# A change to a kernel

A Trainium2 kernel in raw Bass. Each change is traced through the code before it is run; then its result is given, and at the end why.

## The inputs

From the reference program:

~~~python
D_MODEL = 1024
BATCH = 1
SEQ = 512
DEPTH = 2
HG_HEADS = 4
HG_DIM = 128
HG_WIDTH = HG_HEADS * HG_DIM
HG_CHUNK = 64
NSA_HEADS = 8
NSA_KV_HEADS = 2
NSA_GROUP = NSA_HEADS // NSA_KV_HEADS
NSA_DIM = 64
NSA_WIDTH = NSA_HEADS * NSA_DIM
NSA_KV_WIDTH = NSA_KV_HEADS * NSA_DIM
CMP_LEN = 32
CMP_STRIDE = 16
CMP_HIDDEN = 256
SLC_LEN = 64
SLC_TOP = 16
SLC_QBLOCK = 32
WINDOW = 512
SWA_QBLOCK = 128
N_BRANCH = 3
MIX_WIDTH = HG_WIDTH + NSA_WIDTH
D_FF = ((8 * D_MODEL + 3 * 256 - 1) // (3 * 256)) * 256
ROPE_THETA = 10000.0
RMS_EPS = 1e-6
NEG = -1e30
FORCED_SCORE = 1e9
IN_SPLITS = (HG_WIDTH, HG_WIDTH, HG_WIDTH, HG_WIDTH, NSA_WIDTH,
             NSA_KV_WIDTH, NSA_KV_WIDTH, NSA_KV_WIDTH, NSA_KV_WIDTH, NSA_KV_WIDTH, NSA_KV_WIDTH,
             NSA_HEADS * N_BRANCH)
IN_WIDTH = sum(IN_SPLITS)
IN_SPLIT_POINTS = tuple(int(v) for v in np.cumsum(IN_SPLITS)[:-1])
DEPTH_2 = 1
HEAD_DIM = 64
FOX_HEADS = 8
FOX_WIDTH = FOX_HEADS * HEAD_DIM
DIFF_HEADS = 4
def setup_inputs(seed=0):
    out = dict(first_inputs(seed))
    for name, value in second_inputs(seed + 1).items():
        if name != "x":
            out[name + "_2"] = value
    return out
def setup_inputs(seed=0):
    import zlib
    import numpy as np
    out = dict(_drawn_inputs(seed))
    spreads = {}
    factors = {'hg_lb_logits': 5.621,
     'q_gain': 4.261,
     'k_gain': 4.115,
     'cmp_pe_k': 3.168,
     'g_mix_2': 3.455,
     'b_fgate_2': 4.58,
     'lambda_q2_2': 3.255,
     'lambda_k2_2': 8.0,
     'g_diff_sub_2': 7.875,
     'g_cross_2': 8.0,
     'g_mem_2': 8.0,
     'g_ffn_2': 2.915,
     'b_group_2': 8.0,
     'b_expert_2': 8.0,
     'g_final_2': 2.757}
    for name, (base, spread) in spreads.items():
        noise = np.random.default_rng([zlib.crc32(name.encode()), seed]).standard_normal(out[name].shape)
        drawn = base * np.exp(spread * noise) if base else spread * noise
        out[name] = __import__('jax').numpy.asarray(drawn.astype(out[name].dtype))
    for name, factor in factors.items():
        out[name] = (out[name] * factor).astype(out[name].dtype)
    return out
~~~

## The kernel

This version passes the check below. Parts that the changes do not touch are left out, as marked.

~~~python
from contextlib import ExitStack
import numpy as np
import concourse.bass as bass
from concourse import mybir
F32 = mybir.dt.float32
F32R = mybir.dt.float32r
BF16 = mybir.dt.bfloat16
I32 = mybir.dt.int32
ALU = mybir.AluOpType
ACT = mybir.ActivationFunctionType
AX = mybir.AxisListType
P = 128
T = 512
D = 1024
KO = D // P
QT = T // P
# ... lines 17 to 20 left out
FFC = FF // P
RING = 4
MEM = 256
NEXP = 32
TB = 64
OVER = 15
# ... lines 27 to 41 left out
ARENA = 20480
# ... lines 43 to 46 left out
OVB = OVER + 1
NBLK = NEXP + OVB + 2
EMPTY = 8192.0
SPLIT_D = 2
# ... lines 51 to 54 left out
EV = dict(
# ... lines 56 to 71 left out
    silu=FFC, act=FFC, scaled=2 * FFC, sqadd=1,
# ... lines 73 to 75 left out
def build(nc, ring_w, xT_in, cols_in, misc_in, tabs_in, masks_in, par_in, sel_in, pos_in, memT_in, gfin_in,
          w_gate, w_up, w_down, hm_dram, y_dram, out):
    ctx = ExitStack()
    with ctx:
        def sb(name, shape, dt=F32):
            return ctx.enter_context(nc.sbuf_tensor(name, shape, dt))
        PS = ctx.enter_context(nc.psum_tensor("PS", [P, 8, 512], F32))
# ... lines 83 to 112 left out
        arena = sb("arena", [P, ARENA])
        def at_(off, *shape):
            n = int(np.prod(shape))
            assert off + n <= ARENA, (off, n)
            v = arena[:, off:off + n]
            if len(shape) == 2:
                v = v.rearrange("p (a b) -> p a b", b=shape[1])
            elif len(shape) == 3:
                v = v.rearrange("p (a b c) -> p a b c", b=shape[1], c=shape[2])
            elif len(shape) == 4:
                v = v.rearrange("p (a b c d) -> p a b c d", b=shape[1], c=shape[2], d=shape[3])
            return v
# ... lines 125 to 130 left out
        AT = at_(13824, 16, P)
        qr = at_(15872, 4, T)
        kr = at_(17920, 2, T)
        Vn = at_(18944, 4, 256)
        VC = at_(19968, 2, 4, 64)
        E = at_(0, LEVELS, T)
        craw = at_(18944, 2, T)
        keT = at_(7680, 3, 4, P)
        Sst = at_(7680 + 1536, 4, P)
# ... lines 140 to 144 left out
        act = at_(0, FFC, T)
        sq8 = at_(7168, KO, T)
        fq, fk, fv = at_(0, 4, T), at_(2048, 4, T), at_(4096, 4, T)
        dq, dk, dv = at_(6144, 4, T), at_(8192, 4, T), at_(10240, 4, T)
        sga = at_(12288, 16, T)
        memn = at_(12288, KO, MEM)
        merged = sga[:, 0:8, :]
        LOADED = dict(G=8192, U=12288, D=16384)
        HIGH = dict(G=arena_r[:, 0:4096], U=arena_r[:, 4096:8192], D=xl[:, :, :].rearrange("p a b -> p (a b)"))
        def loaded(w, k):
            return arena[:, LOADED[w] + 1024 * k:LOADED[w] + 1024 * k + 1024]
        def high(w, k):
            return HIGH[w][:, 1024 * k:1024 * k + 1024]
        def low(w, k):
            return arena_r[:, LOADED[w] + 1024 * k:LOADED[w] + 1024 * k + 1024]
        yg = [at_(1024 * i, D) for i in range(2 * QT)]
        xtok = ring
        xflat = xT[:, :, :].rearrange("p a b -> p (a b)")
        xg = (xflat[:, 0:D], xflat[:, D:2 * D])
        ysb = (xflat[:, 2 * D:3 * D], xflat[:, 3 * D:4 * D])
        xgT = [xh[:, 2 * u:2 * u + 2, :].rearrange("p a b -> p (a b)").rearrange("p (a b) -> p a b", b=P)
               for u in range(2)]
        turned = PS[:, 0:2, :].rearrange("p c (a b) -> p (c a) b", b=P)
# ... lines 168 to 173 stand in the diff
        ekb = sb("ekb", [P, 4, T])
        ebuf, kdb = ekb[:, 0:2, :], ekb[:, 2:4, :]
        ebl = sb("ebl", [P, 4, 4])
        gmask = maskb[:, K_GRAM:K_GRAM + 8 * P]
        one = sb("one", [P, 1])
        gtmp = sb("gtmp", [P, 8 * P])
# ... lines 180 to 215 left out
        small = sb("small", [P, 16])
        cqT = gtmp[:, :].rearrange("p (a b) -> p a b", b=T)
        coT = tabs[:, :].rearrange("p (a b) -> p a b", b=T)
        gfin = ekb[:, 0:2, :].rearrange("p a b -> p (a b)")
# ... lines 220 to 232 left out
        tabx, taby = hid_i[0:TB, 0:NBLK, :], hid_i[0:TB, NBLK:2 * NBLK, :]
        fold = hidf[:, 2 * NBLK:2 * NBLK + TB]
        ovi = sb("ovi", [P, 24], I32)
        Ab = hidf[:, 2 * NBLK + TB:2 * NBLK + 2 * TB].bitcast(BF16).rearrange("p (q e) -> p q e", e=NEXP)
        sq2b = sq2[:, :, :].rearrange("p a b -> p (a b)").bitcast(BF16)
        rankoh = sq2b[:, 0:8 * TB].rearrange("p (j s) -> p j s", s=TB)
        blkoh = sq2b[:, 8 * TB:8 * TB + 24 * NBLK].rearrange("p (j c b) -> p j c b", c=3, b=NBLK)
        reach = ftmp[:, 0, 0:8 * (NBLK + 1)].rearrange("p (j b) -> p j b", b=NBLK + 1)
        inblk = ftmp[:, 1, 0:8 * NBLK].rearrange("p (j b) -> p j b", b=NBLK)
        hsilu = ftmp[:, 0, :]
        MS = {k: ctx.enter_context(nc.semaphore("m_" + k)) for k in (
            "go", "gx", "gy", "lgT", "lgs", "tr", "te", "hd", "lg", "rq", "rp", "A", "rk", "ro", "oh",
            "tb", "ti", "xt", "xea", "xev", "gc", "uc", "gu", "sl", "hm", "he", "hl", "yea", "yev", "gf", "fa", "fs",
            "ff",
            "useG", "useU", "useD", "highG", "highU", "highD", "lowG", "lowU", "lowD")}
        MS.update({k: [ctx.enter_context(nc.semaphore(f"m_{k}{u}")) for u in range(n)]
                   for k, n in (("xg", 2), ("wG", 2), ("wU", 2), ("wD", 2), ("yd", 2), ("yg", QT))})
        def lin(i, u, mult=1, c=0):
            v = i * (2 * mult) + (u * mult + c)
            return max(v, 0) if isinstance(v, int) else v
        def dma_of(i, u):
            v = (i + u // 2) * 16 + 16
            return max(v, 0) if isinstance(v, int) else v
        def blocks(eng, body, first, end):
            body(first // 2, 0, False, True)
            body(first // 2, 1, True, True)
            with eng.Fori(first // 2 + 1, end // 2 - 1) as i:
                body(i, 0, True, True)
                body(i, 1, True, True)
            body(end // 2 - 1, 0, True, True)
            body(end // 2 - 1, 1, True, False)
# ... lines 264 to 267 left out
        def nsa_items():
            items = []
            for qt in range(QT):
                q = slice(qt * P, qt * P + P)
                cmp, full = [], ([], [])
                for g in range(2):
                    half = slice(64 * g, 64 * g + 64)
# ... lines 275 to 290 left out
                for j, part in enumerate((full[0], cmp, full[1])):
                    part[0]["first"] = max(3 * (qt - 1) + j + 1, 0) if qt else 0
                    part[-1]["last"] = qt, j
# ... lines 294 to 300 left out
        def causal_item(kind, qt, q, kk, pv, L, extra=()):
# ... lines 302 to 373 left out
        LAG_T, LAG_V = 3, 4
# ... lines 375 to 389 left out
        done = slice(0, (QT - 1) * P)
# ... lines 391 to 394 left out
        def _(sp):
            sp.dma_start(xT[:, :, :], xT_in.rearrange("c p t -> p c t")).then_inc(s_in, 16)
            sp.dma_start(mats[:, :], tabs_in[:, 2 * T:2 * T + 5 * P + 1]).then_inc(s_in, 16)
            sp.dma_start(cols[:, :, :], cols_in).then_inc(s_in, 16)
            sp.dma_start(misc_all[:, :, :], misc_in).then_inc(s_in, 16)
            def load_tiles(first, end):
                with sp.Fori(first // RING, end // RING) as i:
                    for s in range(RING):
                        sp.wait_ge(sems["tile"], i * RING + (s + 1))
                        sp.dma_start(ring[:, s, :], ring_w[i * RING + s]).then_inc(slot[s], 16)
            load_tiles(0, RING)
            sp.dma_start(tabs[:, :], tabs_in[:, 0:2 * T]).then_inc(s_tab, 16)
            sp.dma_start(maskb[:, :].bitcast(mybir.dt.uint16), masks_in).then_inc(s_tab, 16)
            load_tiles(RING, PARAMS2_AT)
            sp.dma_start(par[:, 0:M_END], par_in).then_inc(sems["b_in"], 16)
            sp.dma_start(gtmp[:, 0:T].bitcast(I32), pos_in).then_inc(sems["b_in"], 16)
            sp.dma_start(memn[:, :, :], memT_in).then_inc(sems["b_in"], 16)
            load_tiles(PARAMS2_AT, NTILES)
            sp.wait_ge(sems["xs"], nth("xs", DEPTH, 8))
            def load(w, i, u, e):
                for h in range(2):
                    sp.wait_ge(MS["use" + w], lin(i, u, 2, h - 1))
# ... lines 417 to 422 stand in the diff
                    if prev != "first":
                        load("D", i, u - 1, expert(-1))
                if next_:
                    load("G", i, u + 1, expert(1))
            def first_loads(i, e):
                for w in "GUD":
                    load(w, i, 0, e)
            first_loads(0, 0)
            feed(0, 0, lambda d: d, False, True)
            feed(0, 1, lambda d: 1 + d, "first", True)
            with sp.Fori(1, NEXP // 2 - 1) as i:
                for u in range(2):
                    feed(i, u, lambda d: i * 2 + (u + d), True, True)
# ... lines 436 to 450 stand in the diff
            sp.wait_ge(MS["yd"][1], dma_of(NEXP // 2 - 1, 1))
            for qt in range(QT):
                for k in range(2):
                    sp.dma_start(yg[2 * qt + k], y_dram[k, qt]).then_inc(MS["yg"][qt], 16)
            for qt in range(QT):
                sp.wait_ge(MS["ff"], qt + 1)
                sp.dma_start(out[qt], yg[2 * qt]).then_inc(s_out, 16)
            sp.wait_ge(s_out, 16 * QT)
        @block.gpsimd
        def _(pool):
            def split(base, t):
# ... lines 462 to 467 left out
                nc.gpsimd.tensor_tensor(wlo[:, t % RING, :], ring[:, t % RING, :], whi[:, t % 2, :], ALU.subtract
# ... lines 469 to 507 left out
            def gather(i, u):
                pool.wait_ge(MS["xt"], lin(i, u, 1, -1))
                pool.sem_inc(MS["go"], 1)
                nc.gpsimd.tensor_copy(idxi[0:TB, u % 2:u % 2 + 1], tabx[:, i * 2 + u, :]).then_inc(MS["gx"], 1)
                pool.wait_ge(MS["gx"], lin(i, u, 1, 1))
                pool.sem_inc(MS["go"], 1)
# ... lines 514 to 525 stand in the diff
                    ).then_inc(MS["yd"][u % 2], 16)
            pool.wait_ge(MS["hd"], 16 * QT)
            pool.wait_ge(MS["ti"], 1)
            gather(0, 0)
            gather(0, 1)
            def moe_g(i, u, prev, next_):
                gather(i, u + 2)
# ... lines 533 to 544 stand in the diff
        def _(act_e):
            def ln_exp_tables():
                if tables["set"] != "ln exp":
                    act_e.preload_act_table_set("natural_log_exp_and_others")
                tables["set"] = "ln exp"
            tables = {"set": None}
            def norm_rstd(l, n, hn, m, src=xT, w=T, bank=0):
                ln_exp_tables()
# ... lines 553 to 560 left out
                nc.scalar.activation(lnb[:, 0:w], PS[:, bank, 0:w], ACT.Ln, bias=eps[:, 0:1]).then_inc(a_ch, 1)
                act_e.wait_ge(a_ch, a_step())
                nc.scalar.activation(rstd[:, 0:w], lnb[:, 0:w], ACT.Exp, scale=-0.5).then_inc(sems["rstd"], 1)
                if m is not None:
                    for c in range(KO):
                        act_e.wait_ge(sems["xr"], nth("xr", l, 8 * m + c + 1))
                        nc.scalar.activation(xh[:, c, :], xr[:, c, :], ACT.Identity).then_inc(sems["xh"], 1)
            def late_norm(l):
                ln_exp_tables()
                for c in range(KO):
                    act_e.wait_ge(sems["h"], nth("h", l, c + 1))
                    nc.scalar.activation(xh[:, c, :], xT[:, c, :], ACT.Identity, scale=lcol[:, C_FFN + c:C_FFN + c + 1]
# ... lines 573 to 608 left out
            def step(l, kind, i):
# ... lines 610 to 632 left out
                elif kind == "hi" and i == 3:
                    act_e.wait_ge(sems["tile"], nth("tile", l, T_HI + 4))
                    for st in range(4):
                        nc.scalar.activation(Vh[:, st, :], PS[:, 2 + st, :], ACT.Identity).then_inc(sems["vh"], 1)
# ... lines 637 to 660 left out
                elif kind == "gatet":
                    act_e.wait_ge(sems["gatet"], nth("gatet", l, 1))
                    nc.scalar.activation(gates[:, :, :], PS[:, 0, :].rearrange("p (a b) -> p a b", b=P)[:, :, 0:24],
                                         ACT.Identity).then_inc(sems["gates"], 1)
# ... lines 665 to 690 left out
                elif kind == "ket":
                    act_e.wait_ge(sems["ket"], nth("ket", l, i + 1))
                    nc.scalar.activation(keT[:, i, :, :], PS[:, 5 - i % 2, :].rearrange("p (a b) -> p a b", b=P),
                                         ACT.Identity).then_inc(sems["kec"], 1)
                elif kind == "state":
                    act_e.wait_ge(sems["osum"], nth("osum", l, i + 1))
                    nc.scalar.activation(mixT[:, 0:4, i * P:(i + 1) * P],
                                         PS[:, 6 + i % 2, :].rearrange("p (a b) -> p a b", b=P),
                                         ACT.Identity).then_inc(sems["oc"], 1)
# ... lines 700 to 714 left out
                elif kind == "wh":
                    for k in range(4):
                        act_e.wait_ge(sems["hn"], nth("hn", l, k + 1))
                        nc.scalar.activation(woh[k], mixT[:, k, :], ACT.Identity).then_inc(sems["wh"], 1)
                elif kind == "attention":
                    attend(l, NSA)
                elif kind == "ffn":
                    def body(j):
                        for u in range(2):
                            act_e.wait_ge(sems["scaled"], l * (2 * FFC) + j * 4 + (2 * u + 1))
                            act_e.wait_ge(sems["act"], l * FFC + j * 2 + (u + 1))
                            nc.scalar.activation(sq2[:, u, :], ftmp[:, u, :], ACT.Silu).then_inc(sems["silu"], 1)
# ... lines 727 to 729 left out
            def step2(kind, i):
# ... lines 731 to 737 left out
                elif kind == "lam":
                    act_e.wait_ge(sems["dve_once"], ONCE["lam"])
                    nc.scalar.activation(small[:, 0:2], small[:, 0:2], ACT.Exp).then_inc(sems["act_once"], 1)
# ... lines 741 to 767 left out
                elif kind == "tok":
# ... lines 769 to 772 left out
                    for st in range(n):
                        nc.scalar.activation(buf[:, st, :], PS[:, 2 + st, 0:w], ACT.Identity).then_inc(sems[sem], 1)
# ... lines 775 to 777 left out
                elif kind == "selr":
                    act_e.wait_ge(sems["sel"], 16)
                    nc.scalar.activation(sel_r, sel, ACT.Identity).then_inc(sems["act_once"], 1)
# ... lines 781 to 791 left out
            def gate_evac(l, n):
                i = 18 + n // 4
                act_e.wait_ge(sems["tile"], nth("tile", l, tile2_of(i) + 1))
                nc.scalar.activation(sga[:, i - 18, :], PS[:, 2, :], ACT.Identity).then_inc(sems["evac"], 1)
            def attend(l, items):
                ln_exp_tables()
                for s in range(len(items) + 5):
                    if items is BL2:
# ... lines 800 to 802 left out
                        for c in late_chunks(items[s] if s < len(items) else None):
# ... lines 804 to 806 left out
                            nc.scalar.activation(xh[:, c, done], y_mix[c], ACT.Identity).then_inc(sems["yh"], 1)
                    last = items[s - LAG_V - 1] if 0 <= s - LAG_V - 1 < len(items) else None
                    if items is BL2 and last and "last" in last:
                        act_e.wait_ge(sems["ms"], nth("ms", 0, last["last"] + 1))
# ... lines 811 to 845 left out
            ln_exp_tables()
# ... lines 847 to 850 left out
            def highs(w, i, u, quarters=range(4)):
                for k in quarters:
                    act_e.wait_ge(MS["w" + w][k // 2], lin(i, u, 16, 16))
                    nc.scalar.activation(high(w, k), loaded(w, k), ACT.Identity).then_inc(MS["high" + w], 1)
            highs("G", 0, 0)
            act_e.wait_ge(MS["lgT"], 1)
            nc.scalar.activation(lnb[0:36, :], PS[0:36, 0, :], ACT.Identity).then_inc(MS["lgs"], 1)
            for g in range(16):
# ... lines 859 to 861 left out
                nc.scalar.activation(dst, PS[:, 4 + g % 4, :], ACT.Identity).then_inc(MS["te"], 1)
# ... lines 863 to 866 left out
            act_e.dma_start(gfin, gfin_in).then_inc(MS["gf"], 16)
# ... lines 868 to 871 left out
            def xgt_a(i, u):
                act_e.wait_ge(MS["xt"], lin(i, u, 1, 1))
                act_e.wait_ge(MS["useU"], lin(i, u, 2, -2))
                nc.scalar.activation(xgT[u % 2][:, :, 0:TB], turned[:, :, 0:TB], ACT.Identity).then_inc(MS["xea"], 1)
            def copy_g(i, u):
                act_e.wait_ge(MS["useG"], lin(i, u, 2, 2))
                nc.scalar.activation(gsb, PS[:, 2, :], ACT.Identity).then_inc(MS["gc"], 1)
            def copy_u(i, u):
                act_e.wait_ge(MS["useU"], lin(i, u, 2, 2))
                nc.scalar.activation(usb, PS[:, 3, :], ACT.Identity).then_inc(MS["uc"], 1)
            def silu(i, u):
# ... lines 883 to 896 stand in the diff
                    silu(i, u - 1)
                highs("U", i, u, range(2))
                if prev:
                    h_high(i, u - 1)
                highs("U", i, u, range(2, 4))
                if prev:
                    highs("D", i, u - 1, range(SPLIT_D))
                copy_g(i, u)
                if next_:
                    highs("G", i, u + 1, range(2))
# ... lines 907 to 926 stand in the diff
                                ).then_inc(a_ch, 1)
                act_e.wait_ge(a_ch, a_step())
                nc.scalar.activation(small[:, 4 + qt:5 + qt], small[:, qt:qt + 1], ACT.Ln, scale=1.0 / D,
                                           bias=eps[:, 0:1]).then_inc(a_ch, 1)
                act_e.wait_ge(a_ch, a_step())
                nc.scalar.activation(small[:, 8 + qt:9 + qt], small[:, 4 + qt:5 + qt], ACT.Exp, scale=-0.5
                                     ).then_inc(MS["fs"], 1)
        @block.vector
        def _(v):
# ... lines 936 to 939 left out
            def low_parts(l, m):
                for c in range(KO):
                    v.wait_ge(sems["xh"], nth("xh", l, 8 * m + c + 1))
                    nc.vector.tensor_tensor(xl[:, c, :], xr[:, c, :], xh[:, c, :], ALU.subtract
                                            ).then_inc(sems["xn"], 1)
            def stream(l, k, tile, value, buf=None):
# ... lines 946 to 949 left out
                nc.vector.tensor_tensor(xs[:, buf, 1, :], value, xs[:, buf, 0, :], ALU.subtract
                                        ).then_inc(sems["xs"], 1)
            def step(l, kind, i):
# ... lines 953 to 1111 left out
                elif kind == "ffn":
                    with v.Fori(0, FFC // 2) as j:
                        v.wait_ge(sems["rstd"], nth("rstd", l, 2))
                        for u in range(2):
                            v.wait_ge(sems["tile"], l * T_LAYER + j * 4 + (T_FFI + 2 * u + 1 + RING))
                            nc.vector.tensor_tensor(ftmp[:, u, :], PS[:, 2 * u, :], rstd, ALU.mult
                                                    ).then_inc(sems["scaled"], 1)
                            v.wait_ge(sems["tile"], l * T_LAYER + j * 4 + (T_FFI + 2 * u + 2 + RING))
                            nc.vector.tensor_tensor(gtmp[:, T * u:T * u + T], PS[:, 2 * u + 1, :], rstd, ALU.mult
                                                    ).then_inc(sems["scaled"], 1)
                            v.wait_ge(sems["scaled"], l * (2 * FFC) + j * 4 + (2 * u + 2))
                            v.wait_ge(sems["silu"], l * FFC + j * 2 + (u + 1))
# ... lines 1124 to 1134 left out
            def step2(kind, i):
# ... lines 1136 to 1179 left out
                elif kind == "lam":
# ... lines 1181 to 1184 left out
                    nc.vector.tensor_reduce(small[:, 0:2], lnl[:, :, :], AX.X, ALU.add).then_inc(sems["dve_once"], 1)
                    v.wait_ge(sems["act_once"], ONCE["lams"])
                    nc.vector.tensor_tensor(small[:, 2:3], small[:, 0:1], small[:, 1:2], ALU.subtract).then_inc(v_ch, 1)
                    v.wait_ge(v_ch, v_step())
                    nc.vector.tensor_scalar(small[:, 3:4], small[:, 2:3], 0.8 - 0.6, None, ALU.add).then_inc(v_ch, 1)
                    v.wait_ge(v_ch, v_step())
                elif kind == "flog":
# ... lines 1192 to 1196 left out
                    nc.vector.tensor_tensor(lnb[0:8, :], lnb[0:8, :], qg[0:8, 1, :], ALU.subtract).then_inc(v_ch, 1)
# ... lines 1198 to 1244 left out
            def block2_combine(l, qt):
                nc.vector.reciprocal(Rc[:, 0:16], Lt[:, qt % 2, 0:16]).then_inc(v_ch, 1)
                v.wait_ge(v_ch, v_step())
                nc.vector.tensor_scalar(Rc[:, 12:16], Rc[:, 12:16], small[:, 3:4], None, ALU.mult).then_inc(v_ch, 1)
# ... lines 1249 to 1260 left out
                nc.vector.tensor_tensor(oa[:, 0, :], oa[:, 0, :], oa[:, 1, :], ALU.subtract).then_inc(v_ch, 1)
# ... lines 1262 to 1264 left out
                nc.vector.tensor_reduce(small[:, 4:8], by_head(oa[:, 1, :], P), AX.X, ALU.add).then_inc(sems["ms"], 1)
# ... lines 1266 to 1280 left out
            def residual(l, n, last_tile, late=None):
                def low(c):
                    v.wait_ge(sems["xh"], nth("xh", l, late[0] + c + 1))
                    nc.vector.scalar_tensor_tensor(out=xl[:, c, :], in0=xT[:, c, :], scalar=late[1][:, c:c + 1],
                                                   in1=xh[:, c, :], op0=ALU.mult, op1=ALU.subtract
                                                   ).then_inc(sems["xn"], 1)
# ... lines 1287 to 1297 left out
            def nsa_combine(l, last):
                qt, part = last
                b, bank = ((1, 5), (0, 7), (2, 6))[part]
# ... lines 1301 to 1320 left out
            def add_part(l, c, bank):
# ... lines 1322 to 1325 left out
                nc.vector.tensor_tensor(xT[:, c, :], xT[:, c, :], PS[:, bank, :], ALU.add).then_inc(sems["wadd"], 1)
# ... lines 1327 to 1402 left out
            def small_parts(value, n):
                nc.vector.tensor_copy(wsm[:, 0, 0:n], value).then_inc(v_ch, 1)
                v.wait_ge(v_ch, v_step())
                nc.vector.tensor_tensor(wsm[:, 1, 0:n], value, wsm[:, 0, 0:n], ALU.subtract).then_inc(v_ch, 1)
# ... lines 1407 to 1445 left out
            tt, ts, red = nc.vector.tensor_tensor, nc.vector.tensor_scalar, nc.vector.tensor_reduce
# ... lines 1447 to 1455 left out
            def lows(w, i, u, quarters=range(4), each=4):
                for k in quarters:
                    v.wait_ge(MS["high" + w], lin(i, u, each, k + 1))
                    tt(low(w, k), loaded(w, k), high(w, k), ALU.subtract).then_inc(MS["low" + w], 1)
# ... lines 1460 to 1467 left out
            tt(ge, g4, gm.unsqueeze(2).broadcast_to([P, 4, 4]), ALU.subtract).then_inc(MS["rq"], 1)
# ... lines 1469 to 1472 left out
            tt(pri, g4, gm.unsqueeze(2).broadcast_to([P, 4, 4]), ALU.is_equal).then_inc(v_ch, 1)
            v.wait_ge(v_ch, v_step())
            tt(pri, pri, desc[:, 0:4].unsqueeze(1).broadcast_to([P, 4, 4]), ALU.mult).then_inc(v_ch, 1)
# ... lines 1476 to 1478 left out
            tt(goh, pri, prm.unsqueeze(2).broadcast_to([P, 4, 4]), ALU.is_equal).then_inc(v_ch, 1)
# ... lines 1480 to 1491 left out
            def first_best(vmax, oh):
                red(vmax, em[:, :, :], AX.X, ALU.max).then_inc(v_ch, 1)
                v.wait_ge(v_ch, v_step())
                tt(tmpe[:, :, :], em[:, :, :], bc(vmax), ALU.is_equal).then_inc(v_ch, 1)
                v.wait_ge(v_ch, v_step())
                tt(tmpe[:, :, :], tmpe[:, :, :], row(desc), ALU.mult).then_inc(v_ch, 1)
# ... lines 1498 to 1500 left out
                tt(oh[:, :, :], tmpe[:, :, :], bc(prm), ALU.is_equal).then_inc(v_ch, 1)
# ... lines 1502 to 1507 left out
            tt(Ab[:, :, :], oh1[:, :, :], oh2[:, :, :], ALU.add).then_inc(MS["A"], 1)
            tt(dd, v2, v1, ALU.subtract).then_inc(MS["rq"], 1)
# ... lines 1510 to 1518 left out
            tt(wts[:, 0, :], prm, gs, ALU.mult).then_inc(v_ch, 1)
            v.wait_ge(v_ch, v_step())
            tt(wts[:, 1, :], wts[:, 0, :], e1, ALU.mult).then_inc(v_ch, 1)
# ... lines 1522 to 1526 left out
            ts(ovc, cnt, 1.0 / TB, -0.5 / TB, ALU.mult, ALU.add).then_inc(v_ch, 1)
# ... lines 1528 to 1538 left out
            tt(ovs, incl, ovc, ALU.subtract).then_inc(v_ch, 1)
            v.wait_ge(v_ch, v_step())
            tt(addr, ovs, E_, ALU.subtract).then_inc(v_ch, 1)
            v.wait_ge(v_ch, v_step())
            ts(addr, addr, float(NEXP - 1), float(TB), ALU.add, ALU.mult).then_inc(v_ch, 1)
            v.wait_ge(v_ch, v_step())
            ts(tmpe[:, :, :], ps_rank, float(TB) - 0.5, None, ALU.is_ge).then_inc(v_ch, 1)
            v.wait_ge(v_ch, v_step())
            tt(tmpe[:, :, :], tmpe[:, :, :], row(addr), ALU.mult).then_inc(v_ch, 1)
            v.wait_ge(v_ch, v_step())
            tt(rnk[:, :, :], tmpe[:, :, :], ps_rank, ALU.add).then_inc(v_ch, 1)
            v.wait_ge(v_ch, v_step())
            ts(addr, E_, float(TB), None, ALU.mult).then_inc(v_ch, 1)
            v.wait_ge(v_ch, v_step())
            tt(rnk[:, :, :], rnk[:, :, :], row(addr), ALU.add).then_inc(v_ch, 1)
            v.wait_ge(v_ch, v_step())
            for k, oh in enumerate((oh1, oh2)):
                tt(tmpe[:, :, :], rnk[:, :, :], oh[:, :, :], ALU.mult).then_inc(v_ch, 1)
# ... lines 1557 to 1562 left out
            ts(quot, pos8, 1.0 / TB, None, ALU.mult).then_inc(v_ch, 1)
# ... lines 1564 to 1572 left out
            tt(inblk[:, :, :], reach[:, :, 0:NBLK], reach[:, :, 1:], ALU.subtract).then_inc(v_ch, 1)
# ... lines 1574 to 1585 left out
            tt(j8, jj, er(ovs), ALU.is_ge).then_inc(v_ch, 1)
            v.wait_ge(v_ch, v_step())
            tt(j8b, jj, er(incl), ALU.is_lt).then_inc(v_ch, 1)
            v.wait_ge(v_ch, v_step())
            tt(j8, j8, j8b, ALU.mult).then_inc(v_ch, 1)
            v.wait_ge(v_ch, v_step())
            tt(j8, j8, er(E_), ALU.mult).then_inc(v_ch, 1)
            v.wait_ge(v_ch, v_step())
            red(small[:, 0:16], j8, AX.X, ALU.add).then_inc(v_ch, 1)
            v.wait_ge(v_ch, v_step())
            nc.vector.tensor_copy(ovi[:, 0:16], small[:, 0:16]).then_inc(v_ch, 1)
            v.wait_ge(v_ch, v_step())
            nc.vector.tensor_copy(ovi[:, 16:17], incl[:, 31:32]).then_inc(MS["ro"], 1)
            tt(fold, ident[:, 0:TB], ident[:, TB:P], ALU.add)
            seen, at_p, at_q = (PS[0:TB, 7, NBLK * c:NBLK * c + NBLK] for c in range(3))
            rowx, rowy = inblk[0:TB, 0, :], inblk[0:TB, 1, :]
# ... lines 1602 to 1604 left out
            tt(rowx, rowx, at_p, ALU.add).then_inc(v_ch, 1)
# ... lines 1606 to 1610 left out
            ts(rowy, rowx, T - 0.5, -float(T), ALU.is_ge, ALU.mult).then_inc(v_ch, 1)
            v.wait_ge(v_ch, v_step())
            tt(rowy, rowx, rowy, ALU.add).then_inc(v_ch, 1)
            v.wait_ge(v_ch, v_step())
            nc.vector.tensor_copy(tabx[:, :, 0], rowy).then_inc(MS["ti"], 1)
            def xgt_v(i, u):
# ... lines 1617 to 1634 stand in the diff
                    hidden(i, u - 1)
                lows("U", i, u, range(2))
                if prev:
                    h_low(i, u - 1)
                lows("U", i, u, range(2, 4))
                if prev:
# ... lines 1641 to 1660 stand in the diff
                v.wait_ge(MS["yg"][qt], 32)
                y1, y2 = yg[2 * qt], yg[2 * qt + 1]
                nc.vector.scalar_tensor_tensor(out=y1, in0=y1, scalar=wts[:, 0, qt:qt + 1], in1=xtok[:, qt, :],
                                                     op0=ALU.mult, op1=ALU.add).then_inc(v_ch, 1)
# ... lines 1665 to 1674 stand in the diff
            def mm3(out, a, b, start, stop):
                mm(out, a[0], b[0], start=start, stop=False)
                mm(out, a[0], b[1], start=False, stop=False)
                return mm(out, a[1], b[0], start=False, stop=stop)
            def weights(t, cols):
                return whi[:, t % 2, cols], wlo[:, t % RING, cols]
            def feature_major(l, out, t, wait, wait_low=None):
                if wait is None:
                    for c in range(KO):
                        ins = mm3(out, weights(t, slice(c * P, c * P + P)), (xh[:, c, :], xl[:, c, :]),
                                  start=(c == 0), stop=(c == 7))
                    return ins
                for c in range(KO):
                    pe.wait_ge(sems["xh"], nth("xh", l, wait + c + 1))
                    for w in weights(t, slice(c * P, c * P + P)):
                        mm(out, w, xh[:, c, :], start=(c == 0 and w.name == whi.name), stop=False)
                for c in range(KO):
                    pe.wait_ge(sems["xn"], nth("xn", l, (wait if wait_low is None else wait_low) + c + 1))
                    ins = mm(out, whi[:, t % 2, c * P:c * P + P], xl[:, c, :], start=False, stop=(c == 7))
                return ins
            def step(l, kind, i):
# ... lines 1696 to 1740 left out
                elif kind == "rs":
# ... lines 1742 to 1748 left out
                    mm(dst, ones_64, sq2[:, i % 2, 0:n], start=True, stop=True).then_inc(sems["stat"], 1)
                elif kind == "rr":
# ... lines 1751 to 1754 left out
                    mm(dst, rotm, qnb[:, i % 2, 0:n], start=True, stop=True).then_inc(sems["rot"], 1)
# ... lines 1756 to 1766 left out
                elif kind == "cmph":
# ... lines 1768 to 1772 left out
                    for pr in range(16):
# ... lines 1774 to 1779 left out
                        for hc in range(2):
                            of = 186 * hc + 62 * (1 - part)
# ... lines 1782 to 1831 left out
                elif kind == "hn":
# ... lines 1833 to 1837 left out
                    mm(PS[:, 2 + i % 2, :], ones_h, sq2[:, i % 2, :], start=True, stop=True).then_inc(sems["hst"], 1)
# ... lines 1839 to 1864 left out
                elif kind == "ffn":
                    for u in range(4):
                        pe.wait_ge(sems["split"], nth("split", l, T_FFI + u + 1))
                        feature_major(l, PS[:, u, :], T_FFI + u, 8 if u == 0 else None).then_inc(sems["tile"], 1)
                        if u == 1:
                            pe.wait_ge(sems["sqadd"], nth("sqadd", l, 1))
                            mm(PS[:, 4, :], ones_d, sq8[:, 0, :], start=True, stop=True).then_inc(sems["sqsum"], 1)
# ... lines 1872 to 1887 left out
            def step2(kind, i):
# ... lines 1889 to 1912 left out
                elif kind == "tok":
# ... lines 1914 to 1921 left out
                    for q in range(nt):
                        pe.wait_ge(sems["split"], nth("split", l, t0 + q + 1))
                        for k in range(per):
                            ko = per * q + k
                            for st in range(n):
                                o, toks, of = PS[:, 2 + st, 0:w], slice(st * P, st * P + P), slice(k * w, k * w + w)
# ... lines 1928 to 1934 left out
                elif kind == "rr":
                    pe.wait_ge(sems["evac"], nth("evac", l, 8 + i + 1))
                    pe.wait_ge(sems["rope"], nth("rope", l, i))
                    mm(PS[:, 7, :], rotm, qnb[:, i % 2, :], start=True, stop=True).then_inc(sems["rot"], 1)
# ... lines 1939 to 1977 left out
            def kouter(l, wait_t, t, k, first, last, chunks=range(8), buf=None):
# ... lines 1979 to 2043 left out
            def out_part(l, c, k, bank):
# ... lines 2045 to 2049 left out
                of = (c % 2 * 4 + k) * P
# ... lines 2051 to 2095 left out
            for qt in range(QT):
                for q in range(qt):
                    mm(PS[:, 1, 32 * qt:32 * qt + 32], ones_b, Ab[:, q, :], start=(q == 0), stop=False)
                mm(PS[:, 1, 32 * qt:32 * qt + 32], before_b, Ab[:, qt, :], start=(qt == 0), stop=True)
            for q in range(QT):
                ins = mm(PS[:, 1, 128:160], ones_b, Ab[:, q, :], start=(q == 0), stop=(q == 3))
            ins.then_inc(MS["rk"], 1)
            pe.wait_ge(MS["oh"], 1)
            for j in range(8):
                ins = mm(PS[0:TB, 7, 0:3 * NBLK], rankoh[:, j, :], blkoh[:, j, :, :].rearrange("p c b -> p (c b)"),
                         start=(j == 0), stop=(j == 7))
            ins.then_inc(MS["tb"], 1)
            def turn_x(i, u):
                pe.wait_ge(MS["xg"][u % 2], dma_of(i, u))
                pe.wait_ge(MS["xev"], lin(i, u, 1, 0))
                for c in range(KO):
                    ins = nc.tensor.transpose(PS[:, c // 4, (c % 4) * P:(c % 4) * P + P],
                                              xg[u % 2][:, c * P:c * P + P], ident)
                ins.then_inc(MS["xt"], 1)
            def gate_up(w, bank, free, i, u):
                pe.wait_ge(MS["xev"], lin(i, u, 1, 1))
                pe.wait_ge(MS[free], lin(i, u, 1, 0))
                for k in range(4):
                    pe.wait_ge(MS["low" + w], lin(i, u, 4, k + 1))
                    for c in (2 * k, 2 * k + 1):
                        of = slice(T * (c % 2), T * (c % 2) + T)
                        mm(PS[:, bank, :], xgT[u % 2][:, c, :], high(w, k)[:, of], start=(c == 0), stop=False)
                        ins = mm(PS[:, bank, :], xgT[u % 2][:, c, :], low(w, k)[:, of], start=False, stop=(c == 7))
                    if k % 2:
                        ins.then_inc(MS["use" + w], 1)
            def turn_gu(i, u):
                pe.wait_ge(MS["uc"], lin(i, u, 1, 1))
                pe.wait_ge(MS["hm"], lin(i, u, 1, 0))
                for j, buf in enumerate((gsb, usb)):
                    for c in range(4):
# ... lines 2131 to 2141 stand in the diff
                        pe.wait_ge(MS["wD"][k // 2], lin(i, u, 16, 16))
                    for j in range(2):
                        of = slice(T * j, T * j + T)
                        out = PS[0:TB, 5 + j, :]
                        if k < SPLIT_D:
                            ins = mm3(out, [x[:, k, :] for x in hTs], (high("D", k)[:, of], low("D", k)[:, of]),
                                      start=(k == 0), stop=False)
                        else:
# ... lines 2150 to 2172 stand in the diff
    return [(w.rstrip("0123456789"), int(w[len(w.rstrip("0123456789")):])) for w in text.split()]
PE_STEPS = steps(
    "norm0 feat0 feat1 feat2 feat3 feat4 feat5 feat6 feat7 feat8 gram0 gram1 feat9 gram2 gram3 feat10 "
    "feat11 feat12 rs0 gram4 gram5 feat13 gram6 gram7 feat14 feat15 rs1 rs2 rr0 feat16 gram8 gram9 rr1 rs3 "
    "gram10 gram11 feat17 rr2 feat18 feat19 gatem0 gram12 rr3 gram13 rs4 gram14 gram15 rs5 hi0 rr4 hi1 hi2 "
# ... lines 2178 to 2325 left out
    for qt in range(QT):
# ... lines 2327 to 2366 left out
~~~

## The check

Each version is built for the chip and then run in the instruction-level simulator with its race detector on. The run must end, and the outputs must be finite and agree with the reference within bounds. A version can fail by a data race, a semaphore race, a deadlock, NaN or inf, wrong values, a read of memory that it has not written, or a refusal by the build. The simulator fills memory that was never written with NaN and refuses most reads of bytes that still belong to an earlier tile.

## Change 1, to the kernel above

~~~diff
--- before.py
+++ after.py
@@ -168,6 +168,7 @@
         gsb, usb = xn[:, 4, :], xn[:, 5, :]
         sT = xn[:, 6, 0:4 * TB]
         hT = xn[:, 6, 4 * TB:8 * TB].rearrange("p (a b) -> p a b", b=TB)
+        hT_last = at_(4096, 4, TB)
         hTs = [whi[:, 0, 4 * TB * j:4 * TB * j + 4 * TB].rearrange("p (a b) -> p a b", b=TB) for j in range(2)]
         ftmp = sb("ftmp", [P, 2, T])
         ekb_r, = aliased(F32R, ("ekb_r", [P, 4, T]))
@@ -417,6 +418,12 @@
                     src = {"G": w_gate, "U": w_up, "D": w_down}[w][e]
                     lo = LOADED[w] + 2048 * h
                     sp.dma_start(arena[:, lo:lo + 2048], src[:, 2048 * h:2048 * h + 2048]).then_inc(MS["w" + w][h], 16)
+            def load_last(i, u, e):
+                for h in range(2):
+                    sp.wait_ge(MS["useG"], lin(i, u, 2, h + 1))
+                    lo = LOADED["G"] + 2048 * h
+                    sp.dma_start(arena[:, lo:lo + 2048], w_down[e][:, 2048 * h:2048 * h + 2048]
+                                 ).then_inc(MS["wD"][h], 16)
             def feed(i, u, expert, prev, next_):
                 if prev:
                     load("U", i, u, expert(0))
@@ -436,15 +443,16 @@
             i = NEXP // 2 - 1
             feed(i, 0, lambda d: NEXP - 2 + d, True, True)
             feed(i, 1, lambda d: NEXP - 1 + d, True, False)
-            load("D", i, 1, NEXP - 1)
+            load_last(i, 1, NEXP - 1)
             sp.wait_ge(MS["ro"], 1)
             with overflow(sp):
+                sp.wait_ge(MS["useD"], lin(i, 1, 2, 2))
                 ex = [sp.value_load(ovi[0:1, j:j + 1], min_val=0, max_val=NEXP - 1) for j in range(OVB)]
                 i = NEXP // 2
                 first_loads(i, ex[0])
                 for j in range(OVB):
                     feed(i, j, lambda d: ex[j + d], False if j == 0 else "first" if j == 1 else True, j + 1 < OVB)
-                load("D", i, OVB - 1, ex[OVB - 1])
+                load_last(i, OVB - 1, ex[OVB - 1])
                 sp.wait_ge(MS["yd"][(OVB - 2) % 2], dma_of(i, OVB - 2))
                 sp.wait_ge(MS["yd"][(OVB - 1) % 2], dma_of(i, OVB - 1))
             sp.wait_ge(MS["yd"][0], dma_of(NEXP // 2 - 1, 0))
@@ -514,12 +522,18 @@
                 pool.indirect_dma_start(xg[u % 2][0:TB, :], None, hm_dram, bass.IndirectOffsetOnAxis(
                     ap=idxi[0:TB, u % 2:u % 2 + 1], axis=0), bounds_check=T - 1, oob_is_err=False
                     ).then_inc(MS["xg"][u % 2], 16)
-            def scatter(i, u):
-                pool.wait_ge(MS["yea"], lin(i, u, 1, 1))
-                pool.wait_ge(MS["yev"], lin(i, u, 1, 1))
+            def scatter(i, u, last=False):
+                if last:
+                    pool.wait_ge(MS["yd"][u % 2], dma_of(i, u - 2))
+                else:
+                    pool.wait_ge(MS["yea"], lin(i, u, 1, 1))
+                    pool.wait_ge(MS["yev"], lin(i, u, 1, 1))
                 pool.sem_inc(MS["go"], 1)
                 nc.gpsimd.tensor_copy(idyi[0:TB, u % 2:u % 2 + 1], taby[:, i * 2 + u, :]).then_inc(MS["gy"], 1)
                 pool.wait_ge(MS["gy"], lin(i, u, 1, 1))
+                if last:
+                    pool.wait_ge(MS["yea"], lin(i, u, 1, 1))
+                    pool.wait_ge(MS["yev"], lin(i, u, 1, 1))
                 pool.sem_inc(MS["go"], 1)
                 pool.indirect_dma_start(y_dram.rearrange("k q p d -> (k q p) d"), bass.IndirectOffsetOnAxis(
                     ap=idyi[0:TB, u % 2:u % 2 + 1], axis=0), ysb[u % 2][0:TB, :], None, bounds_check=2 * T - 1, oob_is_err=False
@@ -533,12 +547,12 @@
                 if prev:
                     scatter(i, u - 1)
             blocks(pool, moe_g, 0, NEXP)
-            scatter(NEXP // 2 - 1, 1)
+            scatter(NEXP // 2 - 1, 1, True)
             pool.wait_ge(MS["yd"][0], dma_of(NEXP // 2 - 1, 0))
             pool.wait_ge(MS["yd"][1], dma_of(NEXP // 2 - 1, 1))
             with overflow(pool):
                 blocks(pool, moe_g, NEXP, NEXP + OVB)
-                scatter((NEXP + OVB) // 2 - 1, 1)
+                scatter((NEXP + OVB) // 2 - 1, 1, True)
                 pool.wait_ge(MS["yd"][0], dma_of((NEXP + OVB) // 2 - 1, 0))
                 pool.wait_ge(MS["yd"][1], dma_of((NEXP + OVB) // 2 - 1, 1))
         @block.scalar
@@ -883,14 +897,14 @@
                 act_e.wait_ge(MS["gu"], lin(i, u, 1, 1))
                 act_e.wait_ge(MS["hm"], lin(i, u, 1, 0))
                 nc.scalar.activation(sT, PS[:, 4, 0:4 * TB], ACT.Silu).then_inc(MS["sl"], 1)
-            def h_high(i, u):
+            def h_high(i, u, h=hT):
                 act_e.wait_ge(MS["hm"], lin(i, u, 1, 1))
-                nc.scalar.activation(hTs[0][:, 0:SPLIT_D, :], hT[:, 0:SPLIT_D, :], ACT.Identity
+                nc.scalar.activation(hTs[0][:, 0:SPLIT_D, :], h[:, 0:SPLIT_D, :], ACT.Identity
                                      ).then_inc(MS["he"], 1)
-            def y_a(i, u):
+            def y_a(i, u, bank=5):
                 act_e.wait_ge(MS["useD"], lin(i, u, 2, 2))
                 act_e.wait_ge(MS["yd"][(u - 2) % 2], dma_of(i, u - 2))
-                nc.scalar.activation(ysb[u % 2][0:TB, 0:T], PS[0:TB, 5, :], ACT.Identity).then_inc(MS["yea"], 1)
+                nc.scalar.activation(ysb[u % 2][0:TB, 0:T], PS[0:TB, bank, :], ACT.Identity).then_inc(MS["yea"], 1)
             def moe_a(i, u, prev, next_):
                 xgt_a(i, u + 1)
                 if prev:
@@ -907,20 +921,26 @@
                 copy_u(i, u)
                 if next_:
                     highs("G", i, u + 1, range(2, 4))
+                else:
+                    last_a(i, u)
                 if prev:
                     y_a(i, u - 1)
-            def last_a(i):
-                silu(i, 1)
-                h_high(i, 1)
-                highs("D", i, 1, range(SPLIT_D))
-                y_a(i, 1)
+            def last_a(i, u):
+                act_e.wait_ge(MS["useG"], lin(i, u, 2, 2))
+                for k in range(SPLIT_D):
+                    act_e.wait_ge(MS["wD"][k // 2], lin(i, u, 16, 16))
+                    nc.scalar.activation(high("G", k), loaded("G", k), ACT.Identity).then_inc(MS["highD"], 1)
+                silu(i, u)
+                h_high(i, u, hT_last)
             xgt_a(0, 0)
             blocks(act_e, moe_a, 0, NEXP)
-            last_a(NEXP // 2 - 1)
+            y_a(NEXP // 2 - 1, 1, 2)
             with overflow(act_e):
                 highs("G", NEXP // 2, 0)
                 blocks(act_e, moe_a, NEXP, NEXP + OVB)
-                last_a((NEXP + OVB) // 2 - 1)
+                y_a((NEXP + OVB) // 2 - 1, 1, 2)
+            tables["set"] = None
+            ln_exp_tables()
             for qt in range(QT):
                 act_e.wait_ge(MS["fa"], qt + 1)
                 nc.scalar.activation(yg[2 * qt + 1], yg[2 * qt], ACT.Square, accum_out=small[:, qt:qt + 1]
@@ -1617,18 +1637,18 @@
                 v.wait_ge(MS["xea"], lin(i, u, 1, 1))
                 tt(xgT[u % 2][:, :, TB:P], turned[:, :, 0:TB], xgT[u % 2][:, :, 0:TB], ALU.subtract
                    ).then_inc(MS["xev"], 1)
-            def hidden(i, u):
+            def hidden(i, u, h=hT):
                 v.wait_ge(MS["sl"], lin(i, u, 1, 1))
-                tt(hT[:, :, :], sT.rearrange("p (a b) -> p a b", b=TB),
+                tt(h[:, :, :], sT.rearrange("p (a b) -> p a b", b=TB),
                    PS[:, 4, 4 * TB:8 * TB].rearrange("p (a b) -> p a b", b=TB), ALU.mult).then_inc(MS["hm"], 1)
-            def h_low(i, u):
+            def h_low(i, u, h=hT):
                 v.wait_ge(MS["he"], lin(i, u, 1, 1))
-                tt(hTs[1][:, 0:SPLIT_D, :], hT[:, 0:SPLIT_D, :], hTs[0][:, 0:SPLIT_D, :], ALU.subtract
+                tt(hTs[1][:, 0:SPLIT_D, :], h[:, 0:SPLIT_D, :], hTs[0][:, 0:SPLIT_D, :], ALU.subtract
                    ).then_inc(MS["hl"], 1)
-            def y_v(i, u):
+            def y_v(i, u, bank=6):
                 v.wait_ge(MS["useD"], lin(i, u, 2, 2))
                 v.wait_ge(MS["yd"][(u - 2) % 2], dma_of(i, u - 2))
-                nc.vector.tensor_copy(ysb[u % 2][0:TB, T:D], PS[0:TB, 6, :]).then_inc(MS["yev"], 1)
+                nc.vector.tensor_copy(ysb[u % 2][0:TB, T:D], PS[0:TB, bank, :]).then_inc(MS["yev"], 1)
             def moe_v(i, u, prev, next_):
                 xgt_v(i, u + 1)
                 if prev:
@@ -1641,20 +1661,27 @@
                     lows("D", i, u - 1, range(SPLIT_D), SPLIT_D)
                 if next_:
                     lows("G", i, u + 1)
+                else:
+                    last_v(i, u)
                 if prev:
                     y_v(i, u - 1)
-            def last_v(i):
-                hidden(i, 1)
-                h_low(i, 1)
-                lows("D", i, 1, range(SPLIT_D), SPLIT_D)
-                y_v(i, 1)
+            def last_v(i, u):
+                hidden(i, u, hT_last)
+                for k in range(SPLIT_D):
+                    v.wait_ge(MS["highD"], lin(i, u, SPLIT_D, k + 1))
+                    tt(low("G", k), loaded("G", k), high("G", k), ALU.subtract).then_inc(MS["lowD"], 1)
+                h_low(i, u, hT_last)
             xgt_v(0, 0)
             blocks(v, moe_v, 0, NEXP)
-            last_v(NEXP // 2 - 1)
+            y_v(NEXP // 2 - 1, 1, 3)
             with overflow(v):
                 lows("G", NEXP // 2, 0)
                 blocks(v, moe_v, NEXP, NEXP + OVB)
-                last_v((NEXP + OVB) // 2 - 1)
+                y_v((NEXP + OVB) // 2 - 1, 1, 3)
+            def scaled(qt):
+                v.wait_ge(MS["fs"], qt + 1)
+                nc.vector.scalar_tensor_tensor(out=yg[2 * qt], in0=yg[2 * qt], scalar=small[:, 8 + qt:9 + qt],
+                                               in1=gfin, op0=ALU.mult, op1=ALU.mult).then_inc(MS["ff"], 1)
             v.wait_ge(MS["te"], 16)
             v.wait_ge(MS["gf"], 16)
             for qt in range(QT):
@@ -1665,10 +1692,9 @@
                 v.wait_ge(v_ch, v_step())
                 nc.vector.scalar_tensor_tensor(out=y1, in0=y2, scalar=wts[:, 1, qt:qt + 1], in1=y1,
                                                op0=ALU.mult, op1=ALU.add).then_inc(MS["fa"], 1)
-            for qt in range(QT):
-                v.wait_ge(MS["fs"], qt + 1)
-                nc.vector.scalar_tensor_tensor(out=yg[2 * qt], in0=yg[2 * qt], scalar=small[:, 8 + qt:9 + qt],
-                                               in1=gfin, op0=ALU.mult, op1=ALU.mult).then_inc(MS["ff"], 1)
+                if qt:
+                    scaled(qt - 1)
+            scaled(QT - 1)
         @block.tensor
         def _(pe):
             mm = nc.tensor.matmul
@@ -2131,11 +2157,11 @@
                         ins = mm(PS[:, 4, (4 * j + c) * TB:(4 * j + c) * TB + TB], buf[:, c * P:c * P + P], fold,
                                  start=True, stop=True)
                 ins.then_inc(MS["gu"], 1)
-            def down(i, u):
+            def down(i, u, quarters=range(4)):
                 pe.wait_ge(MS["hl"], lin(i, u, 1, 1))
                 pe.wait_ge(MS["yea"], lin(i, u, 1, 0))
                 pe.wait_ge(MS["yev"], lin(i, u, 1, 0))
-                for k in range(4):
+                for k in quarters:
                     if k < SPLIT_D:
                         pe.wait_ge(MS["lowD"], lin(i, u, SPLIT_D, k + 1))
                     else:
@@ -2150,23 +2176,43 @@
                             ins = mm(out, hT[:, k, :], loaded("D", k)[:, of], start=(k == 0), stop=(k == 3))
                     if k % 2:
                         ins.then_inc(MS["useD"], 1)
+            def down_last(i, u):
+                pe.wait_ge(MS["hm"], lin(i, u, 1, 1))
+                for k in (2, 3, 0, 1):
+                    pe.wait_ge(MS["wD"][k // 2], lin(i, u, 16, 16))
+                    if k < SPLIT_D:
+                        pe.wait_ge(MS["hl"], lin(i, u, 1, 1))
+                        pe.wait_ge(MS["lowD"], lin(i, u, SPLIT_D, k + 1))
+                    for j in range(2):
+                        of = slice(T * j, T * j + T)
+                        out = PS[0:TB, 2 + j, :]
+                        if k < SPLIT_D:
+                            ins = mm3(out, [x[:, k, :] for x in hTs], (high("G", k)[:, of], low("G", k)[:, of]),
+                                      start=False, stop=(k == 1))
+                        else:
+                            ins = mm(out, hT_last[:, k, :], loaded("G", k)[:, of], start=(k == 2), stop=False)
+                    if k % 2:
+                        ins.then_inc(MS["useD"], 1)
             def moe_p(i, u, prev, next_):
                 turn_x(i, u + 1)
                 if prev:
                     turn_gu(i, u - 1)
                 gate_up("G", 2, "gc", i, u)
                 gate_up("U", 3, "uc", i, u)
-                if prev:
+                if prev and next_:
                     down(i, u - 1)
+                elif prev:
+                    down(i, u - 1, range(2))
+                    turn_gu(i, u)
+                    down(i, u - 1, range(2, 4))
+                    down_last(i, u)
             pe.wait_ge(MS["te"], 16)
             turn_x(0, 0)
             blocks(pe, moe_p, 0, NEXP)
-            turn_gu(NEXP // 2 - 1, 1)
-            down(NEXP // 2 - 1, 1)
             with overflow(pe):
+                pe.wait_ge(MS["yea"], lin(NEXP // 2 - 1, 1, 1, 1))
+                pe.wait_ge(MS["yev"], lin(NEXP // 2 - 1, 1, 1, 1))
                 blocks(pe, moe_p, NEXP, NEXP + OVB)
-                turn_gu((NEXP + OVB) // 2 - 1, 1)
-                down((NEXP + OVB) // 2 - 1, 1)
 def tile_of(t):
     return t
 def steps(text):
~~~

### Trace

1. The hunks in order.
   - `hT_last = at_(4096, 4, TB)`: a new view of arena words 4096 to 4351.
   - SP: `load_last` puts the last expert's down weights into the G area, waits on `useG`, and increments `wD[h]`. It replaces both final `load("D", ...)` calls. A `useD` wait is added in the overflow.
   - Pool: `scatter(..., last)` moves the `yea`/`yev` waits after the index copy and adds a `yd` wait.
   - ScalarE: `h_high` and `y_a` take parameters; `last_a` runs inside the final body; bank 2 replaces 5; a table preload is added.
   - VectorE: the same for `hidden`, `h_low`, `y_v` and `last_v`, with bank 3 replacing 6; the `scaled` calls are interleaved with the combine.
   - TensorE: `down` takes quarters; `down_last` uses banks 2 and 3 in the order 2, 3, 0, 1; `moe_p` is reordered; the overflow waits on `yea`/`yev`.

2. Is `hT_last` free when it is written? Words 4096 to 4351 lie under `HIGH["U"]`, `arena_r[:, 4096:8192]`, taking `arena_r` to be the F32R view of the arena (its line is left out). The write in `hidden(i, u, hT_last)` waits on `sl`. That follows `gu`, which follows `turn_gu`, which waits `uc` at `lin(i, u, 1, 1)`. `copy_u` waits for both `useU` increments, so the U products have finished. The next write, `highs("U")` in the overflow, follows `y_a(..., 2)` on ScalarE, and that waits for the full `useD`. The `yg[4]` load follows the final `yd` waits. The area is free.

3. Banks 2 and 3: `down_last` waits `hm` for the last expert, which lies behind `uc`. `copy_u` follows `copy_g` on ScalarE, a strict FIFO, so both banks have been copied out. The first product in each bank is k = 2 with `start=(k == 2)`, the last is k = 1 with `stop=(k == 1)`. Each bank is one group, started once. `useD` rises after k = 3 and k = 1, twice, as `lin(i, u, 2, 2)` expects.

4. Are `hTs` overwritten while `down(i, u - 1)` reads them? TensorE issues `down(i, u - 1, range(2))`, then `turn_gu(i, u)`. `h_high` and `h_low` of the last expert are behind `gu`. The Trainium skill states that matmuls start and complete in program order, so the `gu` increment follows the reads of quarters 0 and 1. Quarters 2 and 3 read `hT`, which the last expert leaves alone.

5. Is the G area free of readers when `load_last` fills it? With i = 15, u = 1 it waits `useG` at 15*4 + 2 + h + 1, that is 63 for h = 0 and 64 for h = 1. These are the increments after quarters 1 and 3 of `gate_up("G")` for expert 31. Each quarter's `low` was complete before its product. No reader of the overwritten half remains. ScalarE writes `high("G")` only after 64. The memory itself is ordered.

6. Is the semaphore of that load ordered too? Expert 30's down weights come from `load("D", 15, 0, ...)` inside `feed(15, 1, ...)` and also increment `wD[0]` and `wD[1]`. With 30 experts before, `wD[0]` stands at 480. Expert 30's half brings it to 496 and `load_last` to 512. The waits are `lin(15, 0, 16, 16)` = 496 and `lin(15, 1, 16, 16)` = 512. The removed call waited `useD` at 15*4 + 2 + h - 1, that is 61 or 62, so expert 30's half had been used, hence landed, before the next DMA on that semaphore was issued. `load_last` has no such wait.

7. Does `useG` = 63 imply it indirectly? TensorE in `moe_p(15, 1)` runs `turn_x(15, 2)`, `turn_gu(15, 0)`, then `gate_up("G", ...)`. Its waits are `xev`, `gc` for expert 30 and `lowG` for expert 31. The `gc` increment comes from `copy_g` in `moe_a(15, 0)`. The `lowG` increments come from `lows("G", i, u + 1)` in `moe_v(15, 0)`. In those bodies ScalarE and VectorE touch the D weights of expert 29 only. Expert 30's D weights are first awaited in `moe_a(15, 1)`, at `highs("D", i, u - 1, range(SPLIT_D))`, and by `down(15, 0)` after `gate_up("U", ...)`. Neither precedes the G products of expert 31. `turn_gu(15, 0)` and `turn_x(15, 2)` do not await `wD` either.

8. Does SP order the two DMAs itself? Between expert 30's `load("D")` and `load_last` it only waits on `useG`. The first load is issued after `useD` 59 and 60, the `down` of expert 29, which runs just before `moe_p(15, 1)`. It can be in flight while the G products run. The Trainium skill says completion is not FIFO per issuing engine, and that with two DMAs in flight on one semaphore a wait can pass before the first has landed. For example, `wD[0]` can reach 496 with some of expert 30's 16 increments missing and as many of `load_last`'s present. ScalarE's wait for 496 then passes over partly stale `loaded("D", k)`. The same holds for `wD[1]` and the wait in `down(15, 0, range(2, 4))`, since half 1 is guarded only by `useG` = 64. This is a wait that different increments can meet. The overflow repeats it with u = 15.

9. Cycles: `last_a` precedes `y_a(i, u - 1)`, and needs `gu` from `turn_gu(i, u)`, which follows `down(i, u - 1, range(2))`. That half needs `lowD`, issued before `last_v`, and the previous expert's `yea`/`yev`. Nothing needs the later `y_a` first, since `down_last` writes other banks. No cycle appears.

10. The scatter: index copy 31 waits `yd[1]` at `dma_of(15, -1)` = 240, so its `idyi` column is free. `yea` and `yev` are awaited before the DMA. In the overflow, SP waits `useD` 64 before `first_loads` rewrites G, and TensorE waits `yea`/`yev` before reusing banks 2 and 3. `scaled(qt - 1)` needs `fs` = qt, which follows from `fa` = qt, already given. All closed.

11. The finding is step 8: the `wD` increments of expert 30 and of the last load have lost their order. It exists on every run in the non-overflow path, whatever the actual timing. Wrong values or stale reads would only follow from it on some schedules. The forecast is that the detector reports a semaphore race on `wD`.

Verdict before the run: it fails with a semaphore race (chance of passing: 10 in 100).

### Result

The version failed with a semaphore race.

~~~text
SemaphoreRace: Activation (I-3571) waits for semaphore $245 m_wD0 >= 496, which can be met by SP (I-287) (incremented it to 496) and also by SP (I-291) (incremented it to 512): on hardware the wait may pass after either.
~~~

## Trying a fix

Step 8 found it: I-287 is likely expert 30's `wD[0]` load, ending at 496, and I-291 `load_last`, ending at 512, before ScalarE's 496 wait. Each half needs its earlier landing awaited on SP; `load_last` serves both halves and the overflow, whose count is 752.

~~~diff
--- before.py
+++ after.py
@@ -422,4 +422,5 @@
                 for h in range(2):
                     sp.wait_ge(MS["useG"], lin(i, u, 2, h + 1))
+                    sp.wait_ge(MS["wD"][h], lin(i, u, 16, 0))
                     lo = LOADED["G"] + 2048 * h
                     sp.dma_start(arena[:, lo:lo + 2048], w_down[e][:, 2048 * h:2048 * h + 2048]
~~~

`lin(15, 1, 16, 0)` is 496, so all of expert 30's increments precede the new DMA's. An increment ordered after those a wait counted is safe, for ScalarE and TensorE alike. The overflow count, 752, also fits. The awaited load is already issued and needs nothing later from SP, so no cycle arises. `useD` is still not awaited before `load_last`. The remaining risk is a second fault in the reordered tail that the first message hid. Chance of passing: 85 in 100.

The patched version passed the check.

The run confirms that the printed pair was a fault and that none was left after the patch in this check; the patched version was not run on a chip. The patch cures the race, because each half's earlier landing now precedes the next issue. It gives up the overlap of expert 30's down load with `load_last`, except that expert 30's half 1 may still be in flight beside `load_last`'s half 0: SP waits in program order, so the wait for half 0 also holds back `load_last`'s half 1. The overflow's 752 is recounted from the lines; the result does not show whether that path ran.

## Why change 1 failed

The rule that decides the case is in the Trainium skill's DMA page: when two in-flight DMAs share a semaphore, early completions of the later one can fill the count of the earlier one, and stale data is read. On hardware ScalarE's wait could so pass over partly stale weights. Before the change, the `useD` wait ahead of the final `load("D", ...)` kept one load in flight on each half's semaphore.

The trace in hindsight. The forecast was right, and steps 6 to 8 decided it; their counts for `wD`, `useG` and `useD` hold.

The failing run settles the `wD[0]` pair on ScalarE's wait. It shows neither the `wD[1]` half awaited by `down(i, u - 1, range(2, 4))` nor the repeat in the overflow with u = 15; both are likely by the same reasoning, and the patched version mends them with the same line. Step 2 took `arena_r` to be a view of the arena from a left-out line, and said so.

To carry over. When a load moves to another buffer and its issue wait changes with it, check whether the old wait also kept its completion semaphore to one DMA in flight. If it did, a wait for that semaphore's earlier count before the new DMA restores the order and leaves every later absolute count as it was.
